# A change to a kernel

A Trainium2 kernel in raw Bass. Each change is traced through the code before it is run; then its result is given, and at the end why.

## The inputs

From the reference program:

~~~python
D_MODEL = 1024
BATCH = 1
SEQ = 1024
DEPTH = 1
HEAD_DIM = 64
D_MIX = D_MODEL
D_ATTN = D_MIX // 2
D_SGU = D_MIX - D_ATTN
N_ATTN_HEADS = D_ATTN // HEAD_DIM
N_SGU_GROUPS = D_SGU // HEAD_DIM
SGU_GROUP_DIM = D_SGU // N_SGU_GROUPS
D_IN_PROJ = 3 * D_ATTN + 2 * D_SGU
DILATED_BRANCHES = ((128, 1), (512, 4), (2048, 16))
SGU_CHUNK = 128
D_FF = 4 * D_MODEL
N_REL_BUCKETS = 32
REL_MAX_DISTANCE = 1024
RMS_EPS = 1e-6
LN_EPS = 1e-5
NEG_INF = -1e30
N_HEADS = 8
N_KV_HEADS = 2
ATTN_WIDTH = N_HEADS * HEAD_DIM
CONV_CH = D_MODEL - ATTN_WIDTH
N_IDX_HEADS = 8
IDX_DIM = 64
TOPK_MAX = 256
CONV_K = 31
D_FF_2 = 4 * D_MODEL
ROPE_THETA = 500000.0
Q_BLOCK = 128
EPS = 1e-6
SPLITS = (ATTN_WIDTH, N_KV_HEADS * HEAD_DIM, N_KV_HEADS * HEAD_DIM,
          N_IDX_HEADS * IDX_DIM, IDX_DIM, N_IDX_HEADS, 2 * CONV_CH)
D_IN = ATTN_WIDTH + 4 * N_KV_HEADS * HEAD_DIM // 2 + N_IDX_HEADS * IDX_DIM + IDX_DIM + N_IDX_HEADS + 2 * CONV_CH
_drawn_inputs = setup_inputs
def setup_inputs(seed=0):
    out = dict(first_inputs(seed))
    for name, value in second_inputs(seed + 1).items():
        if name != "x":
            out[name + "_2"] = value
    return out
def setup_inputs(seed=0):
    import zlib
    import numpy as np
    out = dict(_drawn_inputs(seed))
    spreads = {}
    factors = {'sgu_ln_b': 5.699,
     'b_ada_2': 6.038,
     'g_mix_2': 8.0,
     'conv_b_2': 56.694,
     'conv_norm_g_2': 44.689,
     'conv_norm_b_2': 64.0,
     'g_mlp_2': 8.0,
     'g_final_2': 8.408}
    for name, (base, spread) in spreads.items():
        noise = np.random.default_rng([zlib.crc32(name.encode()), seed]).standard_normal(out[name].shape)
        drawn = base * np.exp(spread * noise) if base else spread * noise
        out[name] = __import__('jax').numpy.asarray(drawn.astype(out[name].dtype))
    for name, factor in factors.items():
        out[name] = (out[name] * factor).astype(out[name].dtype)
    return out
~~~

## The kernel

This version passes the check below. Parts that the changes do not touch are left out, as marked.

~~~python
from contextlib import ExitStack
import numpy as np
import concourse.bass as bass
from concourse import mybir
F32 = mybir.dt.float32
F32R = mybir.dt.float32r
U32 = mybir.dt.uint32
U8 = mybir.dt.uint8
I32 = mybir.dt.int32
ACT = mybir.ActivationFunctionType
ALU = mybir.AluOpType
AX = mybir.AxisListType
P = 128
S = 1024
D = 1024
KT_N = D // P
HALF = 512
# ... lines 18 to 22 left out
GROUPS = D_FF // D
# ... lines 24 to 27 left out
LEAD = PAD - (CONV_K - 1)
PHASES = 4
# ... lines 30 to 33 left out
FAR = -1e30
HIGHEST = 3.4028234e38
LOWEST = -HIGHEST
RMS_EPS = 1e-6
# ... lines 38 to 40 left out
OUT1 = IN1 + N_IN1
FFN1 = OUT1 + 8
IN2, N_IN2 = FFN1 + 16 * GROUPS, 19
OUT2 = IN2 + N_IN2
FFN2 = OUT2 + 8
FF_PARTS, FF_TILES = 8, 4
# ... lines 47 to 56 left out
VCOL, _n = {}, 0
for _name, _k in VECS:
    VCOL[_name] = _n
    _n += _k
N_VEC = _n
A_VEC = 16544
# ... lines 63 to 67 left out
A_WLO = A_WHI + 8192
A_XT = A_WLO + 8192
A_XH = A_XT + 32768
A_XL = A_XH + 32768
A_R = A_XL + 32768
N_STRIP = 512
N_TABLE = 2 * S + 2 * N_STRIP
# ... lines 75 to 89 left out
    for col in range(2 * S):
# ... lines 91 to 98 left out
UP, PAIR = 0, 1
# ... lines 100 to 106 left out
def ffn_units():
    up = lambda n, first=0, end=4: [(UP, n, v) for v in range(first, end)]
    units = [(UP, n, v) for n, v in ((0, 0), (0, 1), (1, 0), (0, 2), (1, 1), (0, 3), (1, 2), (1, 3))] + up(2) + up(3)
    for part in range(FF_PARTS - 1):
        pair = lambda p, *qs: [(PAIR, FF_TILES * part + p, q) for q in qs]
        ahead = FF_TILES * (part + 1)
# ... lines 113 to 124 left out
RING_UNITS = [(UP, n, v) for n in range(2) for v in range(4)] + FF_UNITS[8:]
# ... lines 126 to 136 left out
    last = {unit[:2]: at for at, unit in enumerate(FF_UNITS)}
    return sorted(last, key=lambda slab: last[slab])
FF_SLABS = ffn_slabs()
# ... lines 140 to 142 left out
    def __init__(self, sem, n=0):
        self.sem, self.n = sem, n
# ... lines 145 to 147 left out
    def wait(self, eng, by=0):
# ... lines 149 to 151 left out
def build(nc, slabs, ada, xT, vecs, lnrow, sgu_wT, rel_bias, positions, consts, hot, outT, dbg=None):
    ctx = ExitStack()
    def at(name, shape, off, dt=F32):
        return nc.alloc_sbuf_tensor_at(name, shape, dt, offset=off)
    def sem(name):
        return ctx.enter_context(nc.semaphore(name))
    vec = at("vec", [P, N_VEC], A_VEC)
    cst = at("cst", [P, N_CONST], A_CONST)
    ident, swap, ones, flip = (cst[:, n * P:(n + 1) * P] for n in range(4))
# ... lines 161 to 171 left out
    XH = at("XH", [P, KT_N, S], A_XH, F32R)
    XL = at("XL", [P, KT_N, S], A_XL, F32R)
    NORM0 = A_R + 32768
    SQ = [at(f"SQ{b}", [P, S], NORM0 + 4096 * b) for b in range(2)]
    SSQ = at("SSQ", [P, S], NORM0 + 8192)
# ... lines 177 to 184 left out
    TT = [at(f"TT{b}", [P, S], A_XT + 4096 * b) for b in range(2)]
# ... lines 186 to 194 left out
    STRIP = [at(f"STRIP{b}", [P, 2, 384], A_XT + 23552 + 3072 * b) for b in range(2)]
    ROW8 = [at(f"ROW8_{b}", [P, P], A_XT + 29696 + 512 * b) for b in range(2)]
    KH = [at(f"KH{b}", [P, S], A_XT + 4096 * b, F32R) for b in range(2)]
# ... lines 198 to 204 left out
    VONE = [at(f"VONE{b}", [P, 2 * NT, P], A_R + 32768 + 8192 * b) for b in range(2)]
    ATTN = [KT[:, 1, :]] + [QT[:, k, :] for k in range(1, 4)]
    UH = at("UH", [P, KT_N, S], A_R, F32R)
    UL = at("UL", [P, KT_N, S], A_R + 32768, F32R)
# ... lines 209 to 216 stand in the diff
    RL = at("RL", [P, RING, UNIT_COLS], A_R + 69632, F32R)
    RH = at("RH", [P, RING, UNIT_COLS], A_WHI + 4096, F32R)
    WSUM = [at(f"WSUM{b}", [P, 4, UNIT_COLS], at_b) for b, at_b in enumerate((A_WHI, A_R + 79872))]
    EARLY_RAW = at("EARLY_RAW", [P, 2, UNIT_COLS], A_WHI + 14336)
    assert A_R + 79872 + 4096 <= nc.sbuf_usable_end and A_WHI + 14336 + 2048 <= A_XT
# ... lines 222 to 228 left out
    o = A_R
# ... lines 230 to 243 left out
    ANG = [at(f"ANG{b}", [P, S], A_XH + 4096 * b) for b in range(2)]
    TURN, ROUND = at("TURN", [P, S], A_XH + 8192), at("ROUND", [P, S], A_XH + 12288)
# ... lines 246 to 263 left out
    o = A_XT
    CU = at("CU", [P, 4, S + PAD], o); o += 16 * (S + PAD)
# ... lines 266 to 274 left out
    MINUS = at("MINUS", [P, P], o, F32R); o += 512
    assert o <= A_XH
    MASKR = at("MASKR", [P, 3 * P], A_SIG, F32R)
# ... lines 278 to 283 stand in the diff
    RB = small("RB", 8)
    var = small("var", NT)
    root = small("root", NT)
# ... lines 287 to 293 left out
    mod = small("mod", 48)
    scl = small("scl", 16)
    silc = small("silc", 8)
# ... lines 297 to 311 left out
    slab_done = sem("slab_done")
    psum_free = [sem(f"psum_free{b}") for b in range(2)]
# ... lines 314 to 318 left out
    x_hi, x_split = sem("x_hi"), sem("x_split")
# ... lines 320 to 343 left out
    odd_ready, odd_used, even_ready, even_used = sem("odd_ready"), sem("odd_used"), sem("even_ready"), sem("even_used")
    stack_hi, stack_lo = sem("stack_hi"), sem("stack_lo")
    mixed_ready, mixed_mm, gated = sem("mixed_ready"), sem("mixed_mm"), sem("gated")
    dve_seq, act_seq, pool_seq = sem("dve_seq"), sem("act_seq"), sem("pool_seq")
    xre_loaded = [sem(f"xre_loaded{b}") for b in range(4)]
# ... lines 349 to 356 stand in the diff
    raw_copied = sem("raw_copied")
    ki_doubled, wi_turned, wi_ready = sem("ki_doubled"), sem("wi_turned"), sem("wi_ready")
    idx_scores, idx_relu, idx_added, idx_masked = sem("idx_scores"), sem("idx_relu"), sem("idx_added"), sem("idx_masked")
# ... lines 360 to 367 left out
    def V(name, k=0):
        c = VCOL[name] + k
        return vec[:, c:c + 1]
# ... lines 371 to 375 left out
    MIN_AHEAD = 2
    def least_by(n):
        u, c = STEPS[n]
        ahead, length = u + MIN_AHEAD, UNITS2[u][0] + 1
# ... lines 380 to 416 left out
    def far_keys(back, tile):
        c, a = divmod(tile, 2)
        first = S - 1 - c - 4 * (P * a + P - 1)
# ... lines 420 to 426 left out
    def strip(h, d):
# ... lines 428 to 434 left out
        return bass.AP(tensor=s_.tensor, offset=s_.offset + offs[0], ap=[list(s_.ap[0])] + dims)
    def taken(g):
        return psum_free[g % 2], g // 2 + 2
    def slabs_of(eng, g0, first, last, body):
        pairs = (last - first) // 2
        if pairs >= 2:
            with eng.Fori(0, pairs) as t:
                for j in range(2):
                    g = g0 + first + j
                    body(t * 2 + (first + j), t * 2 + g, g % 2, t + g // 2)
            first += 2 * pairs
# ... lines 446 to 451 stand in the diff
    SQUARES_FROM, STAT_AT, MEANS_AT = len(STEPS) - 8, len(STEPS) - 3, FIRST_STEP + CONV_STEPS + 5
    SPREAD_AT = STAT_AT + 2
# ... lines 454 to 459 left out
    def unit_source(unit):
        kind, n, v = unit
# ... lines 462 to 464 left out
        if kind == UP:
# ... lines 466 to 491 left out
    def _(sp):
        def load(g, b):
            sp.dma_start(raw[b][:, :], slabs[bass.ds(g, 1), :, :].rearrange("a p n -> p (a n)")
                         if not isinstance(g, int) else slabs[g, :, :]).then_inc(raw_loaded[b], 16)
        for k in range(KT_N):
            sp.dma_start(XT[:, k, :], xT_v[:, k, :]).then_inc(tile_loaded[k], 16)
        sp.dma_start(cst[:, :], consts).then_inc(params_loaded, 16)
        load(0, 0)
        sp.dma_start(vec[:, :], vecs).then_inc(params_loaded, 16)
# ... lines 501 to 503 left out
        def next_slab(g):
            sp.wait_ge(lo_ready, g - 1)
            load(g, g % 2)
        def load_pairs(first, end):
            with sp.Fori(first, end) as t:
                for j in range(2):
                    sp.wait_ge(lo_ready, t * 2 + (1 + j))
                    load(t * 2 + (2 + j), j)
        def to_phases(j):
            sp.wait_ge(glu_ready, j + 1)
            sp.wait_ge(pool_seq, 3)
            sp.wait_ge(roped, 10)
            if j > 1:
                sp.wait_ge(conv_out, OUT_OF_TILE * (j - 1))
            for q in range(PHASES):
                for g in range(PHASES):
                    sp.dma_start(XP[j % 2][CB * q:CB * (q + 1), g, :], CUQ[CB * g:CB * (g + 1), j, q, :]).then_inc(phases_ready, 16)
        def to_channels(j, g):
            sp.wait_ge(conv_evicted, PHASES * j + g + 1)
            if j == 0:
                sp.wait_ge(conv_used, PHASES)
                sp.wait_ge(wt_moved, 1)
            for at_p in range(PHASES):
# ... lines 527 to 533 stand in the diff
        next_slab(OUT1 + 1)
        load_pairs(OUT1 // 2, first_loop)
        next_slab(IN2 + 16)
        to_phases(0)
        next_slab(IN2 + 17)
        next_slab(IN2 + 18)
        to_phases(1)
        next_slab(OUT2)
        next_slab(OUT2 + 1)
# ... lines 543 to 550 left out
        for s in range(1, len(FF_SLABS)):
            kind, n = FF_SLABS[s]
            b = (FFN2 + s) % 2
            part, at_n = divmod(n, FF_TILES)
            first = FFN2 + 16 * (part // 2)
            if s < 4:
                sp.wait_ge(lo_ready, FFN2 + s - 1)
            else:
                sp.wait_ge(unit_lo, LAST_OF_SLAB[s - 2] + 1 - FIRST_PREPARED)
            if s == EARLY_AT:
                for e in range(2):
                    sp.dma_start(EARLY_RAW[:, e, :], slabs[FFN2 + 16 * GROUPS - 6 + e, :, HALF:HALF + UNIT_COLS]).then_inc(early_loaded, 16)
            if kind == UP:
                load(first + FF_TILES * (part % 2) + UP_ORDER[at_n], b)
            else:
                cols = slice(HALF * (part % 2), HALF * (part % 2 + 1))
                sp.dma_start(raw[b][:, :].rearrange("p (a n) -> p a n", a=2),
                             slabs[first + 8 + at_n:first + 8 + at_n + 5:4, :, cols].rearrange("a p n -> p a n")).then_inc(raw_loaded[b], 16)
        sp.wait_ge(out_stored, 16 * KT_N)
    @block.gpsimd
    def _(pool):
# ... lines 572 to 578 left out
        pool.wait_ge(x_split, KT_N)
        def load_bias(h):
            src = bass.AP(tensor=tab_spill.tensor, offset=h * N_TABLE + S - 896 - (P - 1),
                          ap=[[1, P], [1, 1920]])
            pool.dma_start(BIAS[h % 2][:, :], src).then_inc(bias_loaded[h % 2], 16)
        def load_strips(h):
            src = bass.AP(tensor=tab_spill.tensor, offset=h * N_TABLE + 2 * S, ap=[[1, P], [N_STRIP, 2], [1, 384]])
            pool.dma_start(STRIP[h % 2][:, :, :], src).then_inc(strip_loaded[h % 2], 16)
        pool.dma_start(SGW[:, :, :], sgu_wT.rearrange("p (g t) -> p g t", g=SGU_G)).then_inc(sgu_loaded, 16)
# ... lines 588 to 593 stand in the diff
        load_strips(1)
        pool.wait_ge(lo_ready, OUT1)
        for b in range(2):
            other = halves(b)[1]
            one = ones[other, :].unsqueeze(1).broadcast_to([DH, NT, P])
            pool.tensor_tensor(QR[b][other, :].rearrange("p (t c) -> p t c", c=P), one, one, ALU.subtract).then_inc(query_pad, 1)
        pool.wait_ge(turned, 16)
        pool.wait_ge(slab_done, 1 + OUT1)
        for b in range(2):
            other = halves(b)[1]
            one = ones[other, :].unsqueeze(1).broadcast_to([DH, NT, P])
# ... lines 605 to 647 left out
        for h in range(HEADS):
# ... lines 649 to 662 left out
                scale_head(h - 2)
            if 2 <= h + 1 < HEADS:
                pool.wait_ge(st_taken, NT * h)
# ... lines 666 to 673 stand in the diff
            base_xt[0] += KT_N
        base_xt = [0]
        pool.wait_ge(x_split, 16)
# ... lines 677 to 712 stand in the diff
        pool.wait_ge(spilled, 32)
        pool.memset(CUQ[:, 0:PE_TILES, :, 0:LEAD_N], 0.0).then_inc(pool_seq, 1); pseq.n += 1
        pool.memset(CU[:, PE_TILES:4, 0:PAD], 0.0).then_inc(pool_seq, 1); pseq.n += 1
        pool.memset(MASK01[:, :], 0.0).then_inc(pool_seq, 1); pseq.n += 1
        pseq.wait(pool)
        for c in (0, 2):
            pool.affine_select(out=MASK01[:, c * P:(c + 1) * P], in_=MASK01[:, c * P:(c + 1) * P], compare_op=ALU.is_ge,
                               fill=-FAR, base=0, pattern=[[-1, P]], channel_multiplier=1).then_inc(mask01, 1)
        pool.wait_ge(roped, 1)
        pool.dma_start(KI[DH:P, :], KI[0:DH, :]).then_inc(ki_doubled, 16)
        for n, i in enumerate(range(TOPK_TILE, NT)):
            pool.wait_ge(idx_added, HEADS * (n + 1))
            c = score_at(i) + P * i
            pool.affine_select(out=SC[:, c:c + P], in_=SC[:, c:c + P], compare_op=ALU.is_ge,
                               fill=LOWEST, base=0, pattern=[[-1, P]], channel_multiplier=1).then_inc(idx_masked, 1)
# ... lines 728 to 738 left out
        for q in range(PHASES):
            for g in range(PHASES):
                first = PHASES + 1 - q
                w = vecs[CB * g:CB * (g + 1), VCOL["conv_w"]:VCOL["conv_w"] + 4 * CONV_K].rearrange("p (j k) -> p j k", j=4)
                pool.dma_start(WT[0][CB * q:CB * (q + 1), :, g, first:first + CONV_K], w).then_inc(wt_ready, 16)
# ... lines 744 to 769 left out
        pool.dma_start(XT[:, :, :], spill_v).then_inc(x_back, 16)
# ... lines 771 to 790 left out
    def _(act):
# ... lines 792 to 795 left out
        def hi(g, b, h):
            act.wait_ge(raw_loaded[b], h * 16 + 16)
            if not (isinstance(g, int) and g < 2):
                act.wait_ge(slab_done, g)
            if isinstance(g, int) and g >= FFN2:
                first = 4 * (g - FFN2)
                act.activation(RH[:, first:first + 4, :].rearrange("p r n -> p (r n)"), raw[b][:, :], ACT.Copy).then_inc(hi_ready, 1)
# ... lines 803 to 806 left out
        def square(k, src, wait, sq=SQ):
# ... lines 808 to 811 left out
        def squares(src, wait):
            for k in range(KT_N):
                square(k, src, wait(k))
# ... lines 815 to 994 left out
        def ffn(g0, which):
            def group(grp, last=False):
                for m in range(16):
                    g, b = g0 + m, (g0 + m) % 2
                    h = grp * 8 + g // 2
                    start = isinstance(grp, int) and grp == 0
                    if start and m == (0 if which else 4):
                        hi(g + 2, b, h + 1)
                    elif not (start and m < (2 if which else 6)):
                        hi(grp * 16 + (g + 1), 1 - b, h + (1 if b else 0))
                    if m < 8:
                        u = grp * 8 + (32 * which + m)
                        if which == 0:
                            if start and m < 4:
                                act.wait_ge(first_scaled, m + 1)
                            else:
                                act.wait_ge(psum_free[b], grp * 8 + (g // 2 + 2))
                            act.activation(RELU[:, :], RELU[:, :], ACT.Square).then_inc(usq_ready, 1)
                        else:
                            act.wait_ge(slab_done, grp * 16 + (g + 2))
                            act.wait_ge(usq_ready, u + 1)
                            act.activation(RELU[:, :], Gf[b], ACT.Relu).then_inc(psum_free[b], 1)
                        act.wait_ge(usq_ready, u + 2)
                        act.activation(UH[:, m, :], (USQ if which else RELU)[:, :], ACT.Copy).then_inc(u_hi, 1)
                        if start and which == 0 and m == 0:
                            first_slab(3)
                    elif last and m > 8:
                        square(m - 9, XT, taken(grp * 16 + g - 1), SQF)
# ... lines 1023 to 1197 left out
        def unit_high(r):
            kind, n, v = unit = RING_UNITS[r]
# ... lines 1200 to 1245 left out
        for at_u, (kind, n, v) in enumerate(FF_UNITS):
# ... lines 1247 to 1259 left out
    def _(pe):
        t_sq, t_stat, t_sqr = Tally(sq_used), Tally(stat_ready), Tally(sq_ready)
        t_rstd, t_spread = Tally(rstd_ready), Tally(spread_ready)
        def product(g, b, h, xh, xl, fresh=None, base=0, before_last=None, order=range(KT_N)):
            pe.wait_ge(lo_ready, g + 1)
            pe.wait_ge(psum_free[b], h + 1)
            for at_k, k in enumerate(order):
                if fresh is not None:
                    pe.wait_ge(fresh, base + at_k + 1)
                if before_last and at_k == KT_N - 1:
                    before_last()
                for n, (w, x) in enumerate(((whi, xh), (whi, xl), (wlo, xh))):
                    for half in range(2):
                        last = pe.matmul(G[b][:, half, :], w[b][:, k, :], x[:, k, half * HALF:(half + 1) * HALF],
                                         start=(at_k == 0 and n == 0), stop=(at_k == KT_N - 1 and n == 2))
            last.then_inc(slab_done, 1)
# ... lines 1276 to 1294 left out
        def fill(n, g):
            pe.wait_ge(lo_ready, g + 1)
            pe.wait_ge(psum_free[g % 2], g // 2 + 1)
            for _ in range(n):
                if g == FFN2:
                    pe.matmul(G[g % 2][:, 1, :], RH[:, 0, 0:P], RH[:, 0:2, :], start=True, stop=True)
                else:
                    pe.matmul(G[g % 2][:, 1, :], whi[g % 2][:, 0, :], whi[g % 2][:, 0:4, :], start=True, stop=True)
        def idle_products(n, k):
            for _ in range(n):
                pe.matmul(TP[1][:, 1, :], XH[:, k, 0:P], XH[:, k, 0:HALF], start=True, stop=True)
# ... lines 1306 to 1327 left out
        def norm(g, ahead, ssq=SSQ, sq=SQ):
            norm_stat_last(ssq, sq, between=lambda: fill(2, g))
            fill(7, g)
            norm_spread()
            fill(ahead, g)
# ... lines 1333 to 1372 left out
        def turn_values(j):
            g = IN1 + S_V1 + j
            pe.wait_ge(psum_free[g % 2], g // 2 + 2)
            for which, keys in ((1, near_keys), (0, far_keys)):
                par = 1 - which
                pe.wait_ge(turn_out, 8 + 2 * j + par - 1)
                for t in range(NT):
                    src = keys(TT[g % 2], t)
# ... lines 1381 to 1387 left out
        def turn_mixed(src, n, base, xbase, between=None):
# ... lines 1389 to 1415 left out
        def guard_row(h):
            pe.wait_ge(guard_taken, NT * (h + 1))
            pe.matmul(TP[0][0:NT, 0, 0:P], nega[:, NT * (h % 2):NT * (h % 2 + 1)], flip, start=True, stop=True).then_inc(row_ready, 1)
# ... lines 1419 to 1464 left out
        def dilated_attention():
# ... lines 1466 to 1471 left out
            pe.wait_ge(x_split, 12)
# ... lines 1473 to 1493 left out
        dilated_attention()
        product_pair(OUT1, XH, XL, x_split, 8, order=(4, 5, 6, 7, 0, 1, 2, 3))
# ... lines 1496 to 1524 stand in the diff
                group(grp)
# ... lines 1526 to 1542 stand in the diff
            if m:
                pe.wait_ge(roped, m)
            for half in range(2):
                last = pe.matmul(TP[0][:, half, :], swap, T2[m % 2][:, half * HALF:(half + 1) * HALF],
                                 start=True, stop=True)
            last.then_inc(swapped, 1)
        for m in range(5):
            g = IN2 + m
            if m == 0:
                product_pair(IN2, XH, XL, x_split, 24)
            elif m > 1:
                product(g, g % 2, g // 2, XH, XL)
            if m:
                swap_pairs(m - 1)
            if m == 1:
                for t in range(NT):
# ... lines 1559 to 1564 stand in the diff
        pe.wait_ge(ki_doubled, 16)
        n = 0
        for i in range(TOPK_TILE, NT):
            for h in range(HEADS):
                at_p = slice((h % 2) * DH, (h % 2 + 1) * DH)
# ... lines 1570 to 1578 left out
        def conv_product(n, block):
            j, g = divmod(n, PHASES)
            if block == 0:
                pe.wait_ge(band_ready, n + 1)
                pe.wait_ge(phases_ready, PHASES_OF_TILE * (j + 1))
                if n == PHASES:
                    pe.wait_ge(psum_free[(IN2 + 17) % 2], (IN2 + 17) // 2 + 2)
# ... lines 1586 to 1592 left out
        for m in range(5, 19):
# ... lines 1594 to 1602 left out
            if m == 11:
                pe.wait_ge(psum_free[(g - 1) % 2], (g - 1) // 2 + 2)
# ... lines 1605 to 1621 left out
        def scores_by_key2(n):
# ... lines 1623 to 1634 left out
            pe.matmul(out, mask, UNIT[:, :].unsqueeze(1).broadcast_to([P, 4, P]), start=False, stop=True).then_inc(s2_ready, 1)
        def weighted_values2(n):
# ... lines 1637 to 1646 left out
            pe.matmul(TP[1][:, u % 2, :], VO2[r][:, c, :], PT2[n % 4][:, :], start=(c == 0), stop=(c == i)).then_inc(p2_used, 1)
# ... lines 1648 to 1686 left out
        product_pair(OUT2, XH, XL, x_split, 32, order=(4, 5, 6, 7, 0, 1, 2, 3))
# ... lines 1688 to 1692 left out
        def up_unit(n, v):
            b, r = (FFN2 + n) % 2, RING_AT[(UP, n, v)]
            if n < 2 and v == 0:
                pe.wait_ge(lo_ready, FFN2 + n + 1)
                pe.wait_ge(psum_free[b], (FFN2 + n) // 2 + 1)
# ... lines 1698 to 1701 left out
            for j in range(2):
                k = 2 * v + j
                if n == 0:
                    pe.wait_ge(x_split, 40 + k + 1)
# ... lines 1706 to 1732 left out
        for kind, n, v in FF_UNITS:
# ... lines 1734 to 1746 left out
    def _(dve):
# ... lines 1748 to 1750 left out
        t_rstd, t_spread, t_hf = Tally(rstd_ready), Tally(spread_ready), Tally(hf_ready)
        t_xt = Tally(xt_ready)
        def seq(ins):
# ... lines 1754 to 1760 stand in the diff
            if isinstance(g, int) and g >= FFN2:
                at_g = slice(4 * (g - FFN2), 4 * (g - FFN2) + 4)
                dve.tensor_tensor(RL[:, at_g, :].rearrange("p r n -> p (r n)"), raw[b][:, :],
# ... lines 1764 to 1780 left out
        def norm(width, eps, tiles=KT_N, sq=SQ, ssq=SSQ, first=0, stat=TP[1], between=None, last_on_pe=False, summed=None, ahead=None):
            for k in range(first, tiles - 1 if last_on_pe else tiles):
                add_square(k, sq, ssq)
            if between:
                between()
            if summed:
                dve.wait_ge(*summed)
            elif last_on_pe:
                t_sq.n += 1
                t_squ.n += 1
                t_squ.wait(dve)
            else:
                t_stat.wait(dve, 1)
            t_var.inc(dve.tensor_scalar(var[:, :], stat[:, 0, 0:NT], 1.0 / width, eps, ALU.mult, ALU.add))
            t_var.wait(dve)
            reciprocal_root()
            t_rstd.inc(dve.tensor_tensor(rstd[:, :], y0[:, :], aa[:, :], ALU.mult))
            if ahead:
                ahead()
            t_spread.wait(dve, 1)
        def split_norm(scale, bias, base):
            def low(k):
                dve.wait_ge(x_hi, base + k + 1)
                hi_part = XH[:, k, :].bitcast(F32)
                if bias is None:
                    dve.tensor_tensor(XL[:, k, :], HF[k % 2][:, :], hi_part, ALU.subtract).then_inc(x_split, 1)
                else:
                    dve.scalar_tensor_tensor(out=XL[:, k, :], in0=HF[k % 2][:, :], scalar=bias(k), in1=hi_part,
                                             op0=ALU.add, op1=ALU.subtract).then_inc(x_split, 1)
            for k in range(KT_N):
                if k >= 2:
                    dve.wait_ge(x_split, base + k - 1)
# ... lines 1813 to 1818 left out
        def residual(src, gain, n0, behind=None):
# ... lines 1820 to 1835 left out
        norm(D, RMS_EPS, first=KT_N, ahead=lambda: (lo(0, 0), lo(1, 1)))
# ... lines 1837 to 1866 left out
        def gate(g):
            dve.wait_ge(mixed_mm, g + 1)
            z = NAT[:, 0, :, g * DH:(g + 1) * DH]
            dve.scalar_tensor_tensor(out=z, in0=TP[g % 2][:, 0, :].rearrange("p (n c) -> p n c", n=NT),
                                     scalar=V("sgu_b", g), in1=z, op0=ALU.add, op1=ALU.mult).then_inc(gated, 1)
        def turned_values(j):
            for which in (1, 0):
                dve.wait_ge(turned, 8 + 2 * j + 2 - which)
                dve.tensor_copy(VV[:, which * NT:(which + 1) * NT, j * P:(j + 1) * P], TPf[1 - which].rearrange("p (t c) -> p t c", t=NT)).then_inc(turn_out, 1)
        for m in range(20):
# ... lines 1877 to 1885 left out
            if m == 12:
                sgu_affine(1, ALU.add)
            if 13 <= m < 17:
# ... lines 1889 to 1894 stand in the diff
        def turned_lo(k0, n, base, xbase, between=None):
            for k in range(n):
                if between:
                    between(k)
                dve.wait_ge(turned, base + k + 1)
                dve.wait_ge(x_hi, xbase + k + 1)
                dve.tensor_tensor(XL[:, k0 + k, :], TPf[(base + k) % 2], XH[:, k0 + k, :].bitcast(F32),
                                  ALU.subtract).then_inc(x_split, 1)
        def guard(p):
# ... lines 1904 to 1910 left out
            col = NT * (h % 2) + i
            dve.tensor_tensor_reduce(out=JUNK1[:, :], in0=flat(guard_out(p)), in1=BIAS[h % 2][:, 896 - i * P:896 - i * P + S], scale=1.0,
                                     scalar=HIGHEST, op0=ALU.add, op1=ALU.min,
                                     accum_out=nega[:, col:col + 1]).then_inc(guard_taken, 1)
# ... lines 1915 to 1939 left out
        for k in range(4):
# ... lines 1941 to 1943 left out
            dve.tensor_tensor(XL[:, k, :], ATTN[k], XH[:, k, :].bitcast(F32), ALU.subtract).then_inc(x_split, 1)
        for m in range(8):
# ... lines 1946 to 1949 left out
            dve.wait_ge(slab_done, g + 2)
            dve.tensor_copy(ACC[:, m, :], Gf[g % 2]).then_inc(psum_free[g % 2], 1)
        norm(D, RMS_EPS, first=7, between=lambda: lo(FFN1 + 1, (FFN1 + 1) % 2), last_on_pe=True)
        def low_scaled(k):
            dve.wait_ge(x_hi, 16 + k + 1)
            dve.scalar_tensor_tensor(out=XL[:, k, :], in0=XT[:, k, :], scalar=V("g_pre_ffn", k),
                                     in1=XH[:, k, :].bitcast(F32), op0=ALU.mult, op1=ALU.subtract).then_inc(x_split, 1)
        residual(ACC, lambda k: V("g_post_mix", k), 0, low_scaled)
        t_sq.wait(dve, 2)
        dve.tensor_tensor(SSQ[:, :], ACC[:, 0, :], ACC[:, 1, :], ALU.add).then_inc(sq_used, 2)
# ... lines 1960 to 1966 left out
        norm(D, RMS_EPS, first=KT_N, between=lambda: lo(FFN1 + 3, (FFN1 + 1) % 2))
# ... lines 1968 to 1972 left out
        def angles(m):
# ... lines 1974 to 1980 left out
            if m in (10, 13):
                src, tab = TURN, ANG[m // 13]
                for c in (C1, C2, C3):
                    seq(dve.scalar_tensor_tensor(out=tab[:, :], in0=ROUND[:, :], scalar=-c, in1=src[:, :], op0=ALU.mult,
                                                 op1=ALU.add))
                    src = tab
            if m in (11, 14):
                quarter, tab = (0.25, ANG[0]) if m == 11 else (0.0, ANG[1])
                seq(dve.tensor_scalar(tab[:, :], tab[:, :], float(2 * np.pi * quarter), 3.1415925, ALU.add, ALU.min))
                dve.tensor_scalar(tab[:, :], tab[:, :], -3.1415925, None, ALU.max).then_inc(angle_ready, 1)
        def ffn(g0, which, scale):
            def group(grp, first=False, last=False):
                for m in range(16):
                    g, b = g0 + m, (g0 + m) % 2
                    start = isinstance(grp, int) and grp == 0
                    if start and which == 0 and m < 2:
                        lo(g + 4, b)
                    elif start and m == (0 if which else 4):
# ... lines 1999 to 2010 stand in the diff
                            dve.wait_ge(psum_free[b], g // 2 + 2)
                            if m:
                                dve.wait_ge(u_split, u)
                            dve.tensor_tensor(RELU[:, :], HF[m][:, :], RBS[:, :], ALU.mult).then_inc(first_scaled, 1)
                        elif which == 0:
                            dve.wait_ge(slab_done, grp * 16 + (g + 2))
                            dve.wait_ge(usq_ready, u + 1)
                            if m:
                                dve.wait_ge(u_split, u)
                            dve.scalar_tensor_tensor(out=RELU[:, :], in0=Gf[b], scalar=0.0, in1=RBS[:, :], op0=ALU.max,
                                                     op1=ALU.mult).then_inc(psum_free[b], 1)
                        else:
                            dve.wait_ge(psum_free[b], grp * 8 + (g // 2 + 2))
                            if m:
                                dve.wait_ge(u_split, u)
                            dve.tensor_tensor(USQ[:, :], RELU[:, :], RELU[:, :], ALU.mult).then_inc(usq_ready, 1)
                        dve.wait_ge(usq_ready, u + 2)
# ... lines 2028 to 2030 left out
                    else:
                        if last and m > 8:
                            add_square(m - 9, SQF, SSQF)
                        dve.wait_ge(slab_done, grp * 16 + (g + 2))
                        if first:
# ... lines 2036 to 2038 left out
                        else:
                            ins = dve.scalar_tensor_tensor(out=XT[:, m - 8, :], in0=Gf[b], scalar=scale(m - 8),
                                                           in1=XT[:, m - 8, :], op0=ALU.mult, op1=ALU.add)
                        ins.then_inc(psum_free[b], 1)
                        if last and which == 0:
                            angles(m)
            group(0, first=(which == 0))
            with dve.Fori(1, GROUPS - 1) as grp:
# ... lines 2047 to 2058 stand in the diff
                dve.wait_ge(even_ready, k // 2 + 1)
                if k == 0:
                    dve.tensor_copy(SSQ[:, :], SQ[0][:, :]).then_inc(even_used, 1)
                else:
# ... lines 2063 to 2071 stand in the diff
            dve.wait_ge(swapped, m + 1)
            dve.tensor_tensor(T1[:, :], T2[m % 2][:, :], COS[:, :], ALU.mult)
            seq(dve.tensor_tensor(dst, TPf[0], SIN[:, :], ALU.mult))
            dve.tensor_tensor(dst, dst, T1[:, :], ALU.add).then_inc(roped, 1)
        for m in range(1, 5):
            lo(IN2 + m + 1, (IN2 + m + 1) % 2)
            rope(m - 1, KI[:, :] if m == 1 else QI[:, m - 2, :])
            if m == 1:
                dve.wait_ge(wi_turned, 1)
                seq(dve.tensor_scalar(wi[:, :], TP[1][:, 0, 0:8 * NT], float(np.float32(HEADS ** -0.5)), None, ALU.mult))
        rope(4, QI[:, 3, :])
        lo(IN2 + 6, (IN2 + 6) % 2)
        n = 0
        for i in range(TOPK_TILE, NT):
            sc = SC[:, score_at(i):score_at(i + 1)]
            for h in range(HEADS):
# ... lines 2088 to 2092 left out
                else:
                    dve.wait_ge(idx_added, n)
                    dve.scalar_tensor_tensor(out=sc, in0=r, scalar=w, in1=sc, op0=ALU.mult, op1=ALU.add).then_inc(idx_added, 1)
# ... lines 2096 to 2165 left out
        def key_low(r, cols=slice(0, S)):
            own = halves(r)[0]
            dve.wait_ge(stack_hi, 2 * r + 2)
            if r:
                dve.wait_ge(slab_done, 1 + OUT2)
            for at_p in halves(r):
                dve.tensor_tensor(KL2[r][at_p, cols], KT2[own, cols], KS2[r][own, cols].bitcast(F32), ALU.subtract).then_inc(stack_lo, 1)
# ... lines 2173 to 2240 left out
        def conv_taps(first, end):
            for k in range(first, end):
                j, tap = dve_taps[k]
                w = V("conv_w", j * CONV_K + tap)
                src, so_far = CU[:, j, LEAD + tap:LEAD + tap + S], CU[:, 0, 0:S]
# ... lines 2246 to 2248 left out
                elif tap < CONV_K - 1:
                    dve.wait_ge(dve_seq, tap_done[j])
                    ins = dve.scalar_tensor_tensor(out=so_far, in0=src, scalar=w, in1=so_far, op0=ALU.mult, op1=ALU.add)
                else:
# ... lines 2253 to 2256 left out
                    ins = dve.scalar_tensor_tensor(out=in_time(YC[:, j, :]), in0=of_time(src), scalar=w, in1=of_time(so_far),
# ... lines 2258 to 2267 left out
        for u in range(-MIN_AHEAD, len(UNITS2)):
            ahead = u + MIN_AHEAD
# ... lines 2270 to 2301 left out
        norm(ATT, RMS_EPS, 4, SQ2, SSQ2, first=4, stat=G[1])
# ... lines 2303 to 2326 left out
        norm(D, RMS_EPS, first=7, between=lambda: lo(FFN2 + 1, (FFN2 + 1) % 2), last_on_pe=True)
# ... lines 2328 to 2372 left out
        for at_u, (kind, n, v) in enumerate(FF_UNITS):
# ... lines 2374 to 2382 left out
        norm(D, RMS_EPS, KT_N, SQF, SSQF, first=6, last_on_pe=True)
# ... lines 2384 to 2387 left out
def in_slabs(w, cols=None):
# ... lines 2389 to 2442 left out
        args.append(nc.dram_tensor(name, arrays[name].shape, mybir.dt.from_np(arrays[name].dtype), kind="ExternalInput").ap())
# ... lines 2444 to 2448 left out
~~~

## The check

Each version is built for the chip and then run in the instruction-level simulator with its race detector on. The run must end, and the outputs must be finite and agree with the reference within bounds. A version can fail by a data race, a semaphore race, a deadlock, NaN or inf, wrong values, a read of memory that it has not written, or a refusal by the build. The simulator fills memory that was never written with NaN and refuses most reads of bytes that still belong to an earlier tile.

## Change 1, to the kernel above

~~~diff
--- before.py
+++ after.py
@@ -209,8 +209,9 @@
     RELU = at("RELU", [P, S], A_R + 65536)
     USQ = at("USQ", [P, S], A_R + 65536 + 4096)
     RBS = at("RBS", [P, S], A_R + 65536 + 4096)
-    ADA = [at(f"ADA{b}", [P, KT_N, P], A_R + 65536 + 8192 + 4096 * b) for b in range(2)]
-    RED = [at(f"RED{b}", [P, P], A_R + 65536 + 16384 + 512 * b) for b in range(2)]
+    ADA = [at(f"ADA{b}", [P, KT_N, P], A_R + 65536 + 4096 * b) for b in range(4)]
+    RED = at("RED", [P, 12, P], A_XT + 15872)
+    RED_BACK = at("RED_BACK", [P, 48, P], A_R)
     UOH = at("UOH", [P, PRODUCTS, 2, HALF], A_R, F32R)
     UOL = at("UOL", [P, PRODUCTS, 2, HALF], A_R + 28672, F32R)
     TILE = [at(f"TILE{b}", [P, S], A_R + 57344 + 4096 * b) for b in range(3)]
@@ -278,6 +279,7 @@
     G = [nc.alloc_psum_tensor(f"G{b}", [P, 2, HALF], F32) for b in range(2)]
     TP = [nc.alloc_psum_tensor(f"TP{b}", [P, 2, HALF], F32) for b in range(2)]
     x_spill = nc.dram_tensor("x_spill", [D, S], F32, kind="Internal").ap()
+    red_spill = nc.dram_tensor("red_spill", [12, P, 4 * P], F32, kind="Internal").ap()
     tab_spill = nc.dram_tensor("tab_spill", [HEADS * N_TABLE], F32, kind="Internal").ap()
     tiled = lambda t: t.rearrange("(k p) t -> p k t", p=P)
     xT_v, spill_v, out_v = tiled(xT), tiled(x_spill), tiled(outT)
@@ -349,8 +351,9 @@
     xt_ready = sem("xt_ready")
     spilled, x_back = sem("spilled"), sem("x_back")
     usq_ready, u_hi, u_split = sem("usq_ready"), sem("u_hi"), sem("u_split")
-    ada_loaded = [sem(f"ada_loaded{b}") for b in range(2)]
-    ada_prod, ada_red, mod_col, mod_ready = sem("ada_prod"), sem("ada_red"), sem("mod_col"), sem("mod_ready")
+    ada_loaded = [sem(f"ada_loaded{b}") for b in range(4)]
+    red_spilled, red_back = sem("red_spilled"), sem("red_back")
+    ada_part, ada_red, mod_col, mod_ready = sem("ada_part"), sem("ada_red"), sem("mod_col"), sem("mod_ready")
     silc_ready = sem("silc_ready")
     pos_loaded, angle_ready, rope_ready = sem("pos_loaded"), sem("angle_ready"), sem("rope_ready")
     swapped, roped = sem("swapped"), sem("roped")
@@ -446,6 +449,7 @@
         for m in range(first, last):
             g = g0 + m
             body(m, g, g % 2, g // 2)
+    N_ADA, ADA_FIRST, ADA_PER_SLAB = 48, 16, 3
     N_HF_BEFORE_OUT = 8 * 3 + 4
     PAIR_LAG = 2
     in_time = lambda t: t.rearrange("p (q n) -> p n q", q=PHASES)
@@ -527,7 +531,26 @@
                 p = PHASES - 1 - at_p
                 sp.dma_start(YC[CB * g:CB * (g + 1), j, p * S // PHASES:(p + 1) * S // PHASES],
                              XP[j % 2][CB * at_p:CB * (at_p + 1), g, 0:S // PHASES]).then_inc(conv_out, 16)
-        load_pairs(0, OUT1 // 2 - 1)
+        def ada_load(a):
+            if a >= 4:
+                sp.wait_ge(ada_red, a - 3)
+            else:
+                sp.wait_ge(x_split, KT_N)
+            sp.dma_start(ADA[a % 4][:, :, :].rearrange("p k n -> p (k n)"), ada[a, :, :]).then_inc(ada_loaded[a % 4], 16)
+        def sums_spill(group):
+            sp.wait_ge(ada_red, 4 * group + 4)
+            sp.dma_start(red_spill[group, :, :], RED[:, 4 * (group % 3):4 * (group % 3) + 4, :].rearrange("p a n -> p (a n)")
+                         ).then_inc(red_spilled, 16)
+        next_slab(2)
+        for a in range(N_ADA):
+            if a % ADA_PER_SLAB == 0:
+                next_slab(3 + a // ADA_PER_SLAB)
+            ada_load(a)
+            if a % 4 == 3 and a >= 7:
+                sums_spill(a // 4 - 1)
+        for g in range(3 + N_ADA // ADA_PER_SLAB, OUT1):
+            next_slab(g)
+        sums_spill(N_ADA // 4 - 1)
         sp.wait_ge(guard_scores, NT * (HEADS - 1))
         next_slab(OUT1)
         sp.wait_ge(guard_scores, NT * HEADS)
@@ -588,6 +611,23 @@
         for r in range(2):
             pool.dma_start(LNG[:, r, :], lnrow[r:r + 1, :].broadcast_to([P, ATT])).then_inc(sgu_loaded, 16)
         load_bias(0)
+        def part_sums(a):
+            tile, at_a = ADA[a % 4], 3 * a
+            pool.wait_ge(ada_loaded[a % 4], 16 * (a // 4 + 1))
+            pool.tensor_tensor(tile[:, :, :], tile[:, :, :], silc[:, :].unsqueeze(2).broadcast_to([P, KT_N, P]),
+                               ALU.mult).then_inc(ada_part, 1)
+            pool.wait_ge(ada_part, at_a + 1)
+            pool.tensor_tensor(tile[:, 0:4, :], tile[:, 0:4, :], tile[:, 4:8, :], ALU.add).then_inc(ada_part, 1)
+            pool.wait_ge(ada_part, at_a + 2)
+            pool.tensor_tensor(tile[:, 0:2, :], tile[:, 0:2, :], tile[:, 2:4, :], ALU.add).then_inc(ada_part, 1)
+            pool.wait_ge(ada_part, at_a + 3)
+            if a >= 12:
+                pool.wait_ge(red_spilled, 16 * (a // 4 - 2))
+            pool.tensor_tensor(RED[:, a % 12, :], tile[:, 0, :], tile[:, 1, :], ALU.add).then_inc(ada_red, 1)
+        pool.wait_ge(silc_ready, 1)
+        for a in range(N_ADA):
+            part_sums(a)
+        pool.wait_ge(red_spilled, 4 * N_ADA)
         load_bias(1)
         pool.wait_ge(gated, SGU_G)
         load_strips(0)
@@ -666,8 +706,10 @@
                 load_strips(h + 1)
         scale_head(HEADS - 2)
         scale_head(HEADS - 1)
-        def residual_tiles(src):
+        def residual_tiles(src, between=None):
             for k in range(KT_N):
+                if k == 4 and between:
+                    between()
                 if k >= 4:
                     pool.wait_ge(xt_ready, base_xt[0] + k - 3)
                 pool.dma_start(XRE[:, k % 4, :], src[:, k, :]).then_inc(xre_loaded[k % 4], 16)
@@ -677,36 +719,12 @@
         residual_tiles(xT_v)
         pool.wait_ge(xt_ready, KT_N)
         pool.dma_start(spill_v, XT[:, :, :]).then_inc(spilled, 16)
-        def ada_load(a, b):
-            pool.dma_start(ADA[b][:, :, :].rearrange("p k n -> p (k n)"),
-                           ada[bass.ds(a, 1), :, :].rearrange("a p n -> p (a n)")
-                           if not isinstance(a, int) else ada[a, :, :]).then_inc(ada_loaded[b], 16)
-        pool.wait_ge(x_split, 24)
-        pool.wait_ge(silc_ready, 1)
-        ada_load(0, 0)
-        ada_load(1, 1)
-        with pool.Fori(0, 22) as t:
-            for b in range(2):
-                pool.wait_ge(ada_loaded[b], t * 16 + 16)
-                pool.tensor_tensor(ADA[b][:, :, :], ADA[b][:, :, :],
-                                   silc[:, :].unsqueeze(2).broadcast_to([P, KT_N, P]), ALU.mult).then_inc(ada_prod, 1)
-                pool.wait_ge(ada_red, t * 2 + (1 + b))
-                ada_load(t * 2 + (2 + b), b)
         pool.wait_ge(slab_done, 1 + IN2 - 8)
         pool.dma_start(POSI[:, :], positions.broadcast_to([P, S])).then_inc(pos_loaded, 16)
-        for b in range(2):
-            pool.wait_ge(ada_loaded[b], 16 * 23)
-            pool.tensor_tensor(ADA[b][:, :, :], ADA[b][:, :, :],
-                               silc[:, :].unsqueeze(2).broadcast_to([P, KT_N, P]), ALU.mult).then_inc(ada_prod, 1)
-            pool.wait_ge(ada_red, 45 + b)
-            ada_load(46 + b, b)
-        for b in range(2):
-            pool.wait_ge(ada_loaded[b], 16 * 24)
-            pool.tensor_tensor(ADA[b][:, :, :], ADA[b][:, :, :],
-                               silc[:, :].unsqueeze(2).broadcast_to([P, KT_N, P]), ALU.mult).then_inc(ada_prod, 1)
         pool.wait_ge(spilled, 16)
         pool.wait_ge(slab_done, 1 + IN2)
-        residual_tiles(spill_v)
+        residual_tiles(spill_v, lambda: pool.dma_start(
+            RED_BACK[:, :, :].rearrange("p (h a) n -> p h (a n)", a=4), red_spill.rearrange("h p n -> p h n")).then_inc(red_back, 16))
         pool.wait_ge(xt_ready, 2 * KT_N)
         pool.dma_start(spill_v, XT[:, :, :]).then_inc(spilled, 16)
         pool.wait_ge(x_split, 32)
@@ -1496,29 +1514,17 @@
         slabs_of(pe, OUT1, 2, 8, x1)
         norm(FFN1, 22)
         def ffn(g0, which, xbase):
-            def ada_sum(grp, a):
-                pe.wait_ge(ada_red, grp * 12 + (a + 1))
-                col = grp * 12 + a
-                pe.matmul(TP[1][:, 1, col:col + 1] if isinstance(col, int) else TP[1][:, 1, bass.ds(col, 1)], RED[a % 2][:, :], ones[:, 0:1],
-                          start=True, stop=True).then_inc(mod_col, 1)
             def group(grp, m0=0):
                 for m in range(m0, 16):
                     g, b = g0 + m, (g0 + m) % 2
                     up = m < 8
                     product(grp * 16 + g, b, grp * 8 + g // 2, XH if up else UH, XL if up else UL,
                             *((x_split, xbase) if m == 0 else (u_split, grp * 8 + 32 * which) if m == 8 else ()))
-                    if which == 0 and (up or m % 2):
-                        a = m if up else 8 + (m - 8) // 2
-                        ada_sum(grp, a)
             product_pair(g0, XH, XL, x_split, xbase)
             if which == 0:
                 product(g0 + 2, g0 % 2, g0 // 2 + 1, XH, XL, before_last=lambda: norm_stat(KT_N, SSQ))
                 norm_spread()
-                for m, sums in ((3, (0,)), (4, (1, 2)), (5, (3, 4)), (6, (5, 6))):
-                    product(g0 + m, (g0 + m) % 2, (g0 + m) // 2, XH, XL)
-                    for a in sums:
-                        ada_sum(0, a)
-                group(0, 7)
+                group(0, 3)
             else:
                 group(0, 2)
             with pe.Fori(1, GROUPS - 1) as grp:
@@ -1526,17 +1532,24 @@
             group(GROUPS - 1)
         ffn(FFN1, 0, 16)
         norm(IN2, 24, SSQF, SQF)
+        def modulation_sums(first, end):
+            pe.wait_ge(red_back, 16)
+            for a in range(first, end):
+                pe.matmul(TP[1][:, 1, a:a + 1], RED_BACK[:, a, :], ones[:, 0:1], start=True, stop=True).then_inc(mod_col, 1)
         for n in range(3):
             pe.wait_ge(odd_ready, n + 1)
             columns(SQ[1], TP[1], n == 0, False).then_inc(odd_used, 1)
-            fill(12, IN2)
+            modulation_sums(8 * n, 8 * n + 8)
+            fill(6, IN2)
         pe.wait_ge(even_used, 4)
         columns(SSQ, TP[1], False, False)
         pe.wait_ge(odd_ready, 4)
         columns(SQ[1], TP[1], False, True).then_inc(odd_used, 1)
-        fill(10, IN2)
+        modulation_sums(24, 32)
+        fill(4, IN2)
         norm_spread()
-        fill(14, IN2)
+        modulation_sums(32, N_ADA)
+        fill(4, IN2)
         def swap_pairs(m):
             g = IN2 + m
             pe.wait_ge(psum_free[g % 2], g // 2 + 2)
@@ -1559,6 +1572,8 @@
                     last = pe.transpose(TP[1][:, 0, t * 8:t * 8 + 8], T2[0][DH:DH + 8, t * P:(t + 1) * P],
                                         ident[DH:DH + 8, DH:DH + 8])
                 last.then_inc(wi_turned, 1)
+        pe.wait_ge(mod_ready, 2)
+        idle_products(10, 0)
         swap_pairs(4)
         idle_products(16, 0)
         pe.wait_ge(roped, 5)
@@ -1754,7 +1769,7 @@
             d.inc(ins)
             d.wait(dve)
         dve.memset(RB[0:33, :], 1.0).then_inc(cleared, 1)
-        for n, s in enumerate((slab_done, psum_free[0], psum_free[1], usq_ready, mod_col, mod_col)):
+        for n, s in enumerate((slab_done, psum_free[0], psum_free[1], usq_ready)):
             dve.memset(keep[:, n:n + 1], 0).then_inc(s, 1)
         def lo(g, b):
             dve.wait_ge(hi_ready, g + 1)
@@ -1889,6 +1904,7 @@
                 gate(2 * m - 26)
                 gate(2 * m - 25)
             if m >= 18:
+                dve.wait_ge(ada_red, N_ADA)
                 turned_values(m - 18)
         turned_values(2)
         turned_values(3)
@@ -1999,12 +2015,6 @@
                         lo(g + 2, b)
                     elif not (start and m < (2 if which else 6)):
                         lo(grp * 16 + (g + 1), 1 - b)
-                    if which == 0 and (m < 8 or m % 2):
-                        a = m if m < 8 else 8 + (m - 8) // 2
-                        dve.wait_ge(ada_prod, grp * 12 + (a + 1))
-                        dve.wait_ge(mod_col, grp * 12 + (a + 1))
-                        dve.tensor_reduce(RED[a % 2][:, :], ADA[a % 2][:, :, :].rearrange("p k n -> p n k"), AX.X,
-                                          ALU.add).then_inc(ada_red, 1)
                     if m < 8:
                         u = grp * 8 + (32 * which + m)
                         if which == 0 and first and m < 4:
@@ -2047,12 +2057,6 @@
                 group(grp)
             group(GROUPS - 1, last=True)
         ffn(FFN1, 0, lambda k: 1.0)
-        dve.wait_ge(mod_col, 50)
-        seq(dve.tensor_tensor(mod[:, :], TP[1][:, 1, 0:48], vec[:, VCOL["b_ada"]:VCOL["b_ada"] + 48], ALU.add))
-        for r, name in enumerate(("g_mix", "g_mlp")):
-            last = dve.scalar_tensor_tensor(out=scl[:, 8 * r:8 * r + 8], in0=mod[:, 24 * r + 8:24 * r + 16], scalar=1.0,
-                                            in1=vec[:, VCOL[name]:VCOL[name] + 8], op0=ALU.add, op1=ALU.mult)
-        last.then_inc(mod_ready, 1)
         norm(D, RMS_EPS, KT_N, SQF, SSQF, first=7, between=lambda: lo(IN2 + 1, (IN2 + 1) % 2), last_on_pe=True)
         def add_even(k):
             if k % 2 == 0:
@@ -2063,9 +2067,15 @@
                     dve.wait_ge(even_used, k // 2)
                     dve.tensor_tensor(SSQ[:, :], SSQ[:, :], SQ[0][:, :], ALU.add).then_inc(even_used, 1)
         residual(XT, lambda k: V("g_post_ffn", k), 2, add_even)
-        norm(D, RMS_EPS, first=KT_N, summed=(odd_used, 4))
+        def modulation(cols, norm_gain, at_scl):
+            dve.wait_ge(mod_col, cols.stop)
+            seq(dve.tensor_tensor(mod[:, cols], TP[1][:, 1, cols], vec[:, VCOL["b_ada"] + cols.start:VCOL["b_ada"] + cols.stop], ALU.add))
+            dve.scalar_tensor_tensor(out=scl[:, at_scl:at_scl + 8], in0=mod[:, 3 * at_scl + 8:3 * at_scl + 16], scalar=1.0,
+                                     in1=vec[:, VCOL[norm_gain]:VCOL[norm_gain] + 8], op0=ALU.add, op1=ALU.mult).then_inc(mod_ready, 1)
+        norm(D, RMS_EPS, first=KT_N, summed=(odd_used, 4), ahead=lambda: modulation(slice(0, ADA_FIRST), "g_mix", 0))
         dve.wait_ge(mod_ready, 1)
         split_norm(lambda k: scl[:, k:k + 1], lambda k: mod[:, k:k + 1], 24)
+        modulation(slice(ADA_FIRST, N_ADA), "g_mlp", 8)
         def rope(m, dst):
             if m == 0:
                 dve.wait_ge(rope_ready, 2)
~~~

### Trace

1. The hunks, in order.
- ADA becomes four 4096-byte tiles at A_R+65536..81920. RED becomes [P,12,P] at A_XT+15872..22016. RED_BACK takes A_R..A_R+24576.
- DRAM `red_spill` [12,P,512] is new.
- `ada_loaded` goes to four semaphores. `red_spilled`, `red_back` and `ada_part` are new; `ada_prod` goes.
- Three constants are added.
- SP interleaves slabs, 48 ADA loads and 12 spills.
- Pool adds `part_sums`.
- `residual_tiles` gains `between`. The old Pool ADA code goes, and RED_BACK is loaded at k == 4.
- PE drops `ada_sum` and starts `group(0, 3)`. `modulation_sums` writes TP[1] bank 1, and ten idle products wait for `mod_ready`.
- DVE drops the `mod_col` seeds, waits for `ada_red` before `turned_values`, drops the reductions, and computes `mod` in two parts.

2. Space and shapes. ADA ends at A_R+81920, below A_R+83968, which a printed assert already bounds by the usable end. RED ends at 22016, and STRIP begins at 23552. A spill moves four rows of 128 floats, 512 per partition, matching `red_spill`. RED_BACK splits 48 into 12 by 4, so row a is chunk a. Pool's operands are all SBUF, with fp32 throughout. These shapes agree.

3. Does SP still load each slab once? The ADA loop gives `next_slab(3)` at a=0, slab 4 at a=3, and slab 18 at a=45. The tail starts at 19. DVE's `for m in range(20)` fits OUT1 = 20, so slab 19 completes the list, and the old `load_pairs(0, 9)` also covered 2..19. Slab 18 needs `lo_ready` 17 and slab 19 needs 18, while DVE blocks on ADA only at m=18. On the printed lines no cycle appears. The DVE loop's lo calls and ACT's production of `silc_ready` are left out.

4. ADA slot reuse. Loads 0..3 wait `x_split` 8. Load 4 waits `ada_red` 1, load 24 waits 21, and load 47 waits 44. Each is the last read of the slot's previous tile. The matching Pool wait is `16 * (a // 4 + 1)` on the slot's own semaphore, and the next load cannot be issued before that tile is reduced. No mixing of two DMAs is possible there.

5. The tree on Pool. For a=0 the waits are `ada_part` 1, 2, 3; for a=47 they are 142, 143, 144. Each follows the increment that makes it true. Rows 0:4 plus 4:8, then 0:2 plus 2:4, then row 0 plus row 1 sum all eight rows. PE contracts partitions with `ones`. The arithmetic gives the same modulation up to rounding.

6. RED slot reuse. Slot a % 12 is written again at a=12. Its guard is:
`if a >= 12: pool.wait_ge(red_spilled, 16 * (a // 4 - 2))`
At a=12 this asks for 16, at a=16 for 32, at a=47 for 144. The count intends spill 0 complete, then spills 0 and 1, and so on. Which spills can have added to it by then?

SP runs spill 0 after load 7, waiting `ada_red` 4. It runs spill 1 after load 11, waiting `ada_red` 8. Between them SP waits `ada_red` 5..8 and `lo_ready` 5 for slab 6. Nothing there waits `red_spilled`. On Pool a=8..11 have no `red_spilled` wait either. placeholder

7. Does queue order close that? Both DMAs come from SP. The Trainium skill's DMA page, on why a DMA adds 16, says each participating engine posts its own +1, and that two in-flight DMAs sharing one semaphore let the earlier threshold pass before the earlier transfer has landed. It also says completion is not FIFO per issuing engine. So, taken by itself, a count of 16 can be made of part of spill 0 and part of spill 1. On that count alone Pool could overwrite RED[:,0,:] while spill 0 still reads it. At a=16 the threshold 32, taken by itself, has the same trouble with spill 2, issued after `ada_red` 12. By itself the guard does not identify the transfer it names.

The final wait, `4 * N_ADA` = 192 = 12 × 16, is sound because it needs every increment. It comes too late for the slots.

8. RED_BACK. Pool has passed 192 before the DRAM read, so `red_spill` is fully written. `slab_done >= 1 + IN2` means the FFN products reading UH are done, so A_R is free of UH. PE's `red_back` 16 comes from one DMA. PE's wait for it precedes the remaining columns, but Pool issues that DMA without waiting on those columns, since its k == 4 position precedes the `xt_ready` wait. No hang follows. Other A_R names in the omitted layout cannot be checked.

9. TP[1] bank 1. PE writes columns 0..7, 8..15, 16..23, then 24..31 before `norm_spread()` and 32..47 after it. DVE's first `modulation` waits `mod_col` 16 and reads columns 0:16 in `ahead`, after rstd is issued. Is PE held off that bank? PE's visible next steps are sums 24..31, a fill, the spread, then sums 32..47; `norm_spread` itself is left out. No printed line makes them wait for this DVE read: `mod_ready` 2 is waited only much later, before `idle_products(10, 0)`. The bytes differ, but the bank and quadrants are the same. The Trainium skill's PSUM page says a TensorE write against a VectorE read there collides even at disjoint columns. This is a second exposure, one bearing on timing: the spread probably separates them in time, without a semaphore.

10. Remaining points. The second `modulation` waits 48, after all sums, and the seeds' removal makes 16 and 48 exact. `split_norm` waits `mod_ready` 1, which covers `mod` 0:16 and `scl` 0:8: bias uses `mod` 0..7 and scale uses `mod` 8..15. `idle_products` overwrites bank 1 only after `mod_ready` 2. PE's `group(0, 3)` covers m=3..15, once each.

11. Weighing. The earliest suspect is step 6: `red_spilled` at a=12, taken by itself, can be met by increments of spill 0 or spill 1, with the RED overwrite behind it. The shared bank of step 9 is met later and depends on overlap or on how bank order is judged. The expected first failure is a semaphore race on `red_spilled`. What remains uncertain is whether two transfers of one queue are treated as ordered by the detector.

Verdict before the run: it fails with a semaphore race (chance of passing: 36 in 100).

### Result

The version failed with a data race.

~~~text
PsumBankConflict: PSUM bank conflict (core 0): DVE READ(TP1) and the earlier PE WRITE(TP1) both use PSUM bank 7, partitions 0-31, and nothing orders them: the earlier instruction is PE instruction #5467 and engine DVE is only synchronized with PE instructions through #5459.
Prior Instruction I-10152 :  PE Matmult out=[dt.float32@TP1_set+543:[[1024, 128], [1, 1]]] in=[dt.float32@cst_50_set+256:[[513, 128], [1, 1]], dt.float32@RED_BACK_119_set+3968:[[6144, 128], [1, 128]]] start_tensor_calc=True stop_tensor_calc=True tile_size=(128, 128) tile_position=(0, 0)  update:S[mod_col]++1
Current Instruction I-17562 : DVE TensorTensor wait:S[mod_col]>=16 out=[dt.float32@mod_202_set:[[48, 128], [1, 16]]] in=[dt.float32@TP1_set+512:[[1024, 128], [1, 16]], dt.float32@vec_49_set+40:[[256, 128], [1, 16]]] op=AluOpType.add  update:S[dve_seq]++1
~~~

## Trying a fix

Step 9 found this bank: TP1+543 is column 31, from sums 24..31, while DVE's read knows PE only through #5459. The repair orders sums 24..31 before that read and sums 32..47 after it. Step 6's `red_spilled` is mended too: each spill waits for its predecessors.

~~~diff
--- before.py
+++ after.py
@@ -540,4 +540,6 @@
         def sums_spill(group):
             sp.wait_ge(ada_red, 4 * group + 4)
+            if group:
+                sp.wait_ge(red_spilled, 16 * group)
             sp.dma_start(red_spill[group, :, :], RED[:, 4 * (group % 3):4 * (group % 3) + 4, :].rearrange("p a n -> p (a n)")
                          ).then_inc(red_spilled, 16)
@@ -1549,4 +1551,5 @@
         fill(4, IN2)
         norm_spread()
+        pe.wait_ge(mod_ready, 1)
         modulation_sums(32, N_ADA)
         fill(4, IN2)
@@ -2069,5 +2072,5 @@
         residual(XT, lambda k: V("g_post_ffn", k), 2, add_even)
         def modulation(cols, norm_gain, at_scl):
-            dve.wait_ge(mod_col, cols.stop)
+            dve.wait_ge(mod_col, N_ADA if at_scl else 2 * ADA_FIRST)
             seq(dve.tensor_tensor(mod[:, cols], TP[1][:, 1, cols], vec[:, VCOL["b_ada"] + cols.start:VCOL["b_ada"] + cols.stop], ALU.add))
             dve.scalar_tensor_tensor(out=scl[:, at_scl:at_scl + 8], in0=mod[:, 3 * at_scl + 8:3 * at_scl + 16], scalar=1.0,
~~~

The first read of bank 7 now follows column 31, and column 32 follows that read through `mod_ready`. DVE issues `rstd` before the read, and PE's first 32 sums need nothing from it, so no cycle appears. Serial spills make each `red_spilled` count name its transfers. The left-out `norm_spread` likely writes another PSUM tensor; if it writes TP[1], a second conflict follows. Left-out users of RED and RED_BACK space are the other risk. Chance of passing: 77 in 100.

The patched version passed the check.

The pass confirms that the bank conflict is gone; the patched version was not run on a chip. The patch cures the fault. The order with the read is required; by waiting for `mod_ready` 1, sums 32..47 also wait for the `scl` step, which does not touch the bank. SP no longer has two spills in flight. The need of the `red_spilled` hunk is not proven by this check. The remarks on `norm_spread` and on other users of RED and RED_BACK space rested on left-out lines; of TP[1], only a write to `TP[1][:, 1, :]` could conflict with that read.

## Why change 1 failed

The deciding rule is the message's: two engines that use one PSUM bank and the same partitions need an order between them, whichever columns they touch. The Trainium skill's PSUM page agrees: a TensorE write and a VectorE read in one bank and quadrant collide even at disjoint columns, with error 1004 and mostly wrong data read. A chip is exposed to harm where they overlap; which sums would overlap was not measured.

Before the change, `dve.wait_ge(mod_col, 50)`, for 48 sums plus two seeds, preceded the only read of the sums.

The trace in hindsight. Step 9 reached the conflict, but it closed softly: "the spread probably separates them in time". That was assumed. In `norm`, `t_rstd.inc(...)` comes directly before `if ahead: ahead()`, so a spread that waits for it, as is likely, is released just before the read. For sums 24..31 the step never compared `odd_used` 4 with their place after it, which alone shows the missing order.

Step 11 then ranked this as dependent on overlap, although the order is missing on every schedule, and put `red_spilled` first. The run reported the bank instead.

Taken by itself, the count of step 6 is loose on a chip: a spill's packets may be spread over several DMA engines, nothing orders those engines, and 16 could be made up from two spills; but at a=12 Pool has first waited for load 12, which SP issues after both spills. With the wait that the patched version adds in `sums_spill`, the count is no longer loose by itself.

To carry over. When one engine reads PSUM results in parts while another keeps using other columns of the same bank and partitions, check that each of those accesses is ordered before the read or after it. A count covering only the columns read does not order the accesses issued after them.
